# A change to a kernel

A Trainium2 kernel in raw Bass. Each change is traced through the code before it is run; then its result is given, and at the end why.

## The inputs

From the reference program:

~~~python
D_MODEL = 1024
BATCH = 1
SEQ = 2048
DEPTH = 1
DEC_BATCH = 8
DEC_SEQ = 4
PAST_LEN = 16384
PAGE_SIZE = 128
D_MIX = D_MODEL
GROUP_W = D_MIX // 4
N_HEADS = 4
HEAD_K = GROUP_W // N_HEADS
HEAD_V = GROUP_W // N_HEADS
GLA_RANK = 16
GATE_NORM = 16.0
CONV_W = 3
POOL_WINDOWS = (2, 4, 8, 16)
POOL_GROUP = GROUP_W // len(POOL_WINDOWS)
POOL_BUF = max(POOL_WINDOWS) - 1
N_META = 16
CHUNK = 16
EPS = 1e-6
COLS = (('a_q', GROUP_W), ('a_k', GROUP_W), ('a_v', GROUP_W), ('a_lr', GLA_RANK), ('a_z', GROUP_W),
        ('b_b', GROUP_W), ('b_c', GROUP_W), ('b_v', GROUP_W), ('b_z', GROUP_W),
        ('c_q', GROUP_W), ('c_f', GROUP_W), ('c_i', GROUP_W), ('c_z', GROUP_W),
        ('d_v', GROUP_W), ('d_z', GROUP_W))
D_IN = sum(w for _, w in COLS)
kernel_name = 'hymba_gla_conv_hgrn2_pool_step'
F32 = jnp.float32
_drawn_inputs = setup_inputs
def setup_inputs(seed: int = 0) -> dict:
    key = jax.random.key(seed)
    ks = jax.random.split(key, 19)
    def nrm(k, shape, scale):
        return jax.random.normal(k, shape, jnp.float32) * scale
    return {
        'x_prompt': nrm(ks[0], (BATCH, SEQ, D_MODEL), 1.0),
        'x_sample': nrm(ks[1], (DEC_BATCH, DEC_SEQ, D_MODEL), 1.0),
        'state_gla': nrm(ks[2], (DEPTH, DEC_BATCH, N_HEADS, HEAD_K, HEAD_V), 0.5),
        'state_conv': nrm(ks[3], (DEPTH, DEC_BATCH, CONV_W - 1, GROUP_W), 1.0),
        'state_hgrn': nrm(ks[4], (DEPTH, DEC_BATCH, N_HEADS, HEAD_K, HEAD_V), 0.5),
        'state_pool': nrm(ks[5], (DEPTH, DEC_BATCH, POOL_BUF, GROUP_W), 1.0),
        'meta_tokens': nrm(ks[6], (N_META, D_MODEL), 1.0),
        'norm_pre': 1.0 + nrm(ks[7], (DEPTH, D_MODEL), 0.1),
        'norm_post': 1.0 + nrm(ks[8], (DEPTH, D_MODEL), 0.1),
        'w_in': nrm(ks[9], (DEPTH, D_MODEL, D_IN), D_MODEL ** -0.5),
        'gla_w_a2': nrm(ks[10], (DEPTH, GLA_RANK, GROUP_W), GLA_RANK ** -0.5),
        'gla_b_a': nrm(ks[11], (DEPTH, GROUP_W), 0.1),
        'gla_norm': 1.0 + nrm(ks[12], (DEPTH, GROUP_W), 0.1),
        'conv_w': nrm(ks[13], (DEPTH, CONV_W, GROUP_W), CONV_W ** -0.5),
        'hgrn_gamma': nrm(ks[14], (DEPTH, GROUP_W), 1.0),
        'hgrn_norm': 1.0 + nrm(ks[15], (DEPTH, GROUP_W), 0.1),
        'pool_w': nrm(ks[16], (DEPTH, len(POOL_WINDOWS), POOL_GROUP, POOL_GROUP), POOL_GROUP ** -0.5),
        'pool_scale': 1.0 + nrm(ks[17], (DEPTH, GROUP_W), 0.1),
        'w_out': nrm(ks[18], (DEPTH, D_MIX, D_MODEL), D_MIX ** -0.5),
    }
def setup_inputs(seed=0):
    import zlib
    import numpy as np
    out = dict(_drawn_inputs(seed))
    spreads = {}
    factors = {}
    for name, (base, spread) in spreads.items():
        noise = np.random.default_rng([zlib.crc32(name.encode()), seed]).standard_normal(out[name].shape)
        drawn = base * np.exp(spread * noise) if base else spread * noise
        out[name] = __import__('jax').numpy.asarray(drawn.astype(out[name].dtype))
    for name, factor in factors.items():
        out[name] = (out[name] * factor).astype(out[name].dtype)
    return out
~~~

## The kernel

This version passes the check below. Parts that the changes do not touch are left out, as marked.

~~~python
from contextlib import ExitStack
import concourse.bass as bass
from concourse import mybir
F32 = mybir.dt.float32
F16 = mybir.dt.float16
BF16 = mybir.dt.bfloat16
U8 = mybir.dt.uint8
ACT = mybir.ActivationFunctionType
ALU = mybir.AluOpType
D = 1024
KD = D // 128
GW = 256
NCF, NCU = 319, 1080
HK = 64
# ... lines 15 to 19 left out
DB, DS = 8, 4
T0 = META + DB * DS
TT = 256
CH = 128
# ... lines 24 to 28 left out
CS = 1.0 / (SH * SW)
# ... lines 30 to 37 left out
ORDER = ("a_q", "a_k", "c_q", "c_f", "a_v", "c_i", "d_v", "d_z", "a_z", "c_z", "b_b", "b_c", "b_v", "b_z")
AT = {g: n * GW for n, g in enumerate(ORDER)}
NU = 2 * len(ORDER)
NSTAGE = 8
# ... lines 42 to 51 left out
def fill_order():
# ... lines 53 to 65 left out
    fills += [
        (NT, "c_f"), (NT, "a_q"), (NT, "a_k"), (NT, "vi0"), (NT, "c_q"), (NT, "vi1"), (NT, "d_v"), (NT, "d_z"),
        (NT, "po"), (NT, "a_z"), (NT, "b_c"), (NT, "b_v"), (NT, "b_b"), (NT, "tails"), (NT, "b_z"), (NT, "c_z"),
    ]
    return fills
SECTION = dict(A=0, B=2, C=4, D=6)
FILLS = fill_order()
# ... lines 73 to 78 stand in the diff
    lr=1, lab=1, lex=1, llg=1, lls=1, bsc=2,
    q=1, k=1, vi=2,
    zf=1, fab=1, fex=1, flg=1, fls=1, kcs=1, kc=1,
    cqe=1, qab=1, qex=1, qlg=1, qls=1, qsg=1, qc=1,
    gs=24, ge=14, gm=26, sc=24, am=24,
    eq=2, dc=2, ks=2, ke=2, kh=2, qt=2, kt=2, kte=2, up=2, va=2, st=4, o=4,
    sq=2, ns=2, nl=2, nr=2, on=2,
    ud=1, hz=4, wn=4, pd=1, od=1, bc=1, ub=1, cv=6, bb=1,
    zev=4, zab=4, zex=4, zlg=4, zls=4, zsg=4, gz=4, mg=4, mhi=4, mlo=4,
    yp=4, ss=2, yln=2, yr=2, yg=2, yo=2,
    tcp=1, tlc=1,
    xhi=2, xlo=2, hx=32, hl=32,
# ... lines 91 to 97 stand in the diff
    if name in ("tcp", "tlc"):
        return 1 if i == 0 else 2
    if name in ("xhi", "xlo", "hx", "hl"):
        return (i - TURNED) * SIGNALS[name] + k
    if i == 0:
        return k
# ... lines 104 to 109 stand in the diff
    return (0, 5, 2)[min(i, BY_FOUR)]
def at_score(i, br, lv):
# ... lines 112 to 129 left out
def program(nc, a, outs):
    ctx = ExitStack()
    with ctx:
        def sb(name, shape, dt=F32):
            return ctx.enter_context(nc.sbuf_tensor(name, shape, dt))
        def ps(name, cols=512):
            return ctx.enter_context(nc.psum_tensor(name, [128, cols], F32))
        w_hi = sb("w_hi", [128, KD, len(ORDER) * GW], F16)
        w_lo = sb("w_lo", [128, KD, len(ORDER) * GW], F16)
# ... lines 139 to 143 left out
        m_hi = sb("m_hi", [128, KD * TT], F16)
        m_lo = sb("m_lo", [128, KD * TT], F16)
        XIN = sb("xin", [128, D])
# ... lines 147 to 150 left out
        A = sb("A", [128, 8, CH])
# ... lines 152 to 155 left out
        B = [sb(f"B{br}", [128, 2, TT]) for br in range(2)]
        X1, X3, X4 = (sb(f"X{n}", [128, 2, TT + 16]) for n in (1, 3, 4))
# ... lines 158 to 171 left out
        ident, bones, gs = cf32[:, 0:128], cf32[:, 128:256], cf32[:, 256:256 + KD]
# ... lines 173 to 182 left out
        stage = [t[:, 2 * n:2 * n + 2, :].rearrange("p k n -> p (k n)").bitcast(F32)
# ... lines 184 to 201 left out
        A0 = spare[0:T0, 0:192].rearrange("p (q t) -> p q t", q=4)
        B0.append(small(spare, 192))
# ... lines 204 to 209 stand in the diff
            return XRES if i == 0 else G[2][:, :, :].rearrange("p j t -> p (j t)")
        def h_of(i):
            if i == 0:
                return h_first
            return [t[:, :].rearrange("p (k t) -> p k t", k=KD) for t in (H_hi[i % 2], H_lo[i % 2])]
# ... lines 215 to 243 left out
        def eq_of(i, br):
            return ((X3, G[0]) if i else (eq0, G0[1]))[br]
        def ke_of(i, br):
            return ((X4, G[2]) if i else (ke0, G0[0]))[br]
# ... lines 248 to 259 stand in the diff
                return KTS[br][0:rows, :, :]
            t = (X2, G[1])[br]
            return t[0:rows, :, :].rearrange("p c (j n) -> p (c j) n", j=2)
        s = {n: ctx.enter_context(nc.semaphore("s_" + n)) for n in SIGNALS}
        s0 = {n: ctx.enter_context(nc.semaphore("f_" + n)) for n in OWN0}
        s["pj"] = ctx.enter_context(nc.semaphore("s_pj"))
        once = {n: ctx.enter_context(nc.semaphore("o_" + n)) for n in (
            "cf32", "cu8", "a2", "lrw", "tin", "pw", "smp", "zero", "cst", "gs", "wlr", "wlrh", "gp",
            "whi", "wlo", "wohi", "wolo", "ylast", "lsq", "xlast", "sdec", "vx", "su", "sv", "svout", "tl", "sout", "fin", "pd0",
            "act", "dve", "pool")}
        for n in range(NSTAGE):
            once["wld%d" % n] = ctx.enter_context(nc.semaphore("o_wld%d" % n))
        for n in range(4):
            once["wold%d" % n] = ctx.enter_context(nc.semaphore("o_wold%d" % n))
        given, last = {}, {}
        def sem(name, i):
            return (s0 if i == 0 and name in OWN0 else s)[name]
        def at(name, i, k):
            if i == 1 and k == 0 and name in OWN0:
                i, k = 0, FIRST.get(name, SIGNALS[name])
            return sem(name, i), nth(name, i, k)
        def give(eng, name, i, k):
            n = nth(name, i, k) - given.get((name, sem(name, i) is s[name]), 0)
            assert n > 0, (name, i, k)
            given[name, sem(name, i) is s[name]] = nth(name, i, k)
            last[eng.engine] = at(name, i, k)
            return sem(name, i), n
        def give1(eng, name):
            given["o_" + name] = given.get("o_" + name, 0) + 1
            last[eng.engine] = (once[name], given["o_" + name])
            return once[name], 1
        def own(eng):
            return last[eng.engine]
        def filled(i, name):
            return s["pj"], FILL[i, name] + 1
        def bank(i, name):
            return pj[FILL[i, name] % 2]
        block = ctx.enter_context(nc.Block())
# ... lines 298 to 303 stand in the diff
            return op[:, 512:512 + TT] if j else M1[:, 0:TT]
        def pooled_of(i):
            return M1[:, TT:2 * TT]
# ... lines 307 to 324 left out
        def pair(t, T):
            return t[:, 0:2 * T].rearrange("p (j t) -> p j t", j=2)
        @block.sync
        def _(sp):
            def load_x(i, c):
                if i == 0:
                    sp.dma_start(XRES[0:META, :], a["meta_tokens"]).then_inc(sem("xin", i), 16)
                    sp.dma_start(XRES[META:T0, :], a["x_sample"].rearrange("b t d -> (b t) d")).then_inc(sem("xin", i), 16)
# ... lines 333 to 338 stand in the diff
                    sp.wait_ge(once["su"], 4)
                sp.dma_start(XIN[:, :], a["x_prompt"][(i - 1) * TT + c * CH:(i - 1) * TT + c * CH + CH, :]
                             ).then_inc(sem("xin", i), 16)
            def load_res(i, c):
                if i == 0:
                    sp.wait_ge(once["wolo"], 2 * KD)
                    sp.dma_start(XRES[0:META, :], a["meta_tokens"]).then_inc(sem("xre", i), 16)
                    sp.dma_start(XRES[META:T0, :], a["x_sample"].rearrange("b t d -> (b t) d")).then_inc(sem("xre", i), 16)
# ... lines 347 to 357 left out
            def turn_lower(i, c):
                sp.wait_ge(*at("xlo", i, c + 1))
                sp.dma_start_transpose(h_of(i)[1][:, :, c * CH:c * CH + CH], x_halves[1]).then_inc(sem("hl", i), 16)
            def store_y(i, c):
                sp.wait_ge(*at("yo", i, c + 1))
                if i == 0:
                    sp.dma_start(outs["y_sample"].rearrange("b t d -> (b t) d"), XRES[META:T0, :]).then_inc(sem("yst", i), 16)
                    return
                sp.dma_start(outs["y_prompt"][(i - 1) * TT + c * CH:(i - 1) * TT + c * CH + CH, :], XRES[:, :]
# ... lines 367 to 380 stand in the diff
            sp.dma_start(cu8w[:, :], a["c_u8"]).then_inc(once["cu8"], 16)
            for u in range(2, 4):
# ... lines 383 to 391 stand in the diff
            for u in range(NSTAGE, NU):
                unit(u)
            sp.dma_start(outs["pool_sample"][:, 0:POOLB - DS, :], a["state_pool"][:, DS:POOLB, :]).then_inc(once["sout"], 16)
            sp.wait_ge(*at("tlc", 0, 1))
            sp.dma_start(outs["conv_sample"].rearrange("b t c -> (b t) c"), tails_at(0)[0:DB * 2, 0:GW]).then_inc(once["sout"], 16)
            sp.dma_start(outs["pool_sample"][:, POOLB - DS:POOLB, :], tails_at(0)[0:DB * DS, GW:2 * GW]).then_inc(once["sout"], 16)
            load_x(2, 0)
            sp.wait_ge(once["sv"], 4)
            for br, name in enumerate(("gla_sample", "hgrn_sample")):
                sp.dma_start(outs[name].rearrange("p (b j v) -> p b j v", b=DB, j=2), SS[br]).then_inc(once["svout"], 16)
            for u in range(2 * KD):
                n, k, col = u % 4, u // 2, 512 * (u % 2)
# ... lines 404 to 536 left out
            pool.tensor_tensor(Gv[R], Bv[R], mid, ALU.subtract).then_inc(*give(pool, "gs", i, subs_done(i, br, lv) - 1))
            pool.tensor_tensor(Gv[L], mid, Bv[L], ALU.subtract).then_inc(*give(pool, "gs", i, subs_done(i, br, lv)))
# ... lines 539 to 551 left out
            pool.tensor_tensor(Gv[L], Gv[L], Kv[L], ALU.mult).then_inc(*give(pool, "gm", i, mults_done(i, br, lv)))
        def key_exponents(i, br):
# ... lines 554 to 560 stand in the diff
            pool.wait_ge(*own(pool))
            if i == 0:
                pool.tensor_tensor(g[:, :, 0:META], b[:, :, META - 1:META].broadcast_to([128, 2, META]),
                                   b[:, :, 0:META], ALU.subtract).then_inc(*give1(pool, "pool"))
                new = seqs(b, META, DB, DS, 0, DS)
                pool.wait_ge(*own(pool))
                pool.tensor_tensor(seqs(g, META, DB, DS, 0, DS), new[:, :, :, DS - 1:DS].broadcast_to([128, 2, DB, DS]),
                                   new, ALU.subtract).then_inc(*give(pool, "ks", i, br + 1))
                return
            bc = b[:, :, :].rearrange("p j (c t) -> p j c t", c=2)
# ... lines 571 to 670 left out
        def proj(i, name, js=(0, 1)):
            T, NC, C = dims(i)
            (hi, lo), b, col = h_of(i), bank(i, name), AT[name]
            if 0 in js:
                fill_wait(i, name)
# ... lines 676 to 683 stand in the diff
                        m = pe.matmul(b[:, j * T:(j + 1) * T], w[:, k, col + 128 * j:col + 128 * j + 128], h[:, k, :],
                                      start=(n == 0 and k == 0), stop=(n == 2 and k == KD - 1))
            if 1 in js:
                m.then_inc(s["pj"], 1)
        def values_proj(i, c, parts=(0, 1)):
            T, NC, C = dims(i)
            (hi, lo), b, col = h_of(i), bank(i, "vi%d" % c), AT["a_v"]
            if 0 in parts:
                fill_wait(i, "vi%d" % c)
# ... lines 693 to 700 stand in the diff
                    m = pe.matmul(b[0:C, :], h[:, k, c * CH:c * CH + C], w[:, k, col:col + 2 * GW],
                                  start=(n == 0), stop=(n == 23))
# ... lines 703 to 733 left out
        def transpose_x(i, c):
# ... lines 735 to 740 left out
            elif i >= 2:
                pe.wait_ge(*at("yo", i - 2, dims(i - 2)[1]))
            elif i == 1:
                pe.wait_ge(*at("hlo", 0, 2))
# ... lines 745 to 751 stand in the diff
            n = at_score(i, br, lv)
            if n or i:
# ... lines 754 to 760 left out
            if i >= BY_FOUR and lv > 0:
                keys, queries = g_four(i, br, lv)
                for c in range(2):
                    for j in range(2):
                        for hh in range(2):
                            for u in range(2):
                                n, col = 2 * c + u, (2 * c + j) * 128
# ... lines 768 to 773 left out
            for c in range(NC):
                for j in range(2):
                    for hh in range(2):
# ... lines 777 to 780 left out
                        else:
                            for u in range(2):
                                L = half(g, hh)[:, j, c * CH + 64 * u:c * CH + 64 * u + 64]
                                R = L.rearrange("p (b w) -> p b w", w=2 * h)[:, :, h:2 * h]
                                col = (2 * c + j) * 128
# ... lines 786 to 801 left out
        def last_scores(i, br):
            keys, queries = g_last(i, br)
            q, k = q_of(i, br), k_of(i, br)
            for c in range(dims(i)[1]):
                for j in range(2):
                    if i == 0:
                        for hh in range(2):
                            col = 256 * j
# ... lines 810 to 816 left out
                    col = (2 * c + j) * 128
# ... lines 818 to 867 left out
        def recall(i, br):
            T, NC, C = dims(i)
            pe.wait_ge(*at("qt", i, br + 1))
            if i == 0:
# ... lines 872 to 879 left out
                m.then_inc(sem("o", i), 1)
                return
            for c in range(NC):
                pe.wait_ge(*at("st", i, 2 * br + c))
                for j in range(2):
                    for hh in range(2):
                        m = pe.matmul(half(M0, hh)[:, j * TT + c * CH:j * TT + c * CH + C], half(S[br][c], hh)[:, j, :],
                                      half(Q[br], hh)[:, j, c * CH:c * CH + C], start=False, stop=True, skip_group_check=True)
# ... lines 888 to 893 stand in the diff
            if i == 0:
                pe.wait_ge(once["pw"], 16)
# ... lines 896 to 911 left out
        def head_sums(i, br):
# ... lines 913 to 917 left out
            X = x_of(i, "AC"[br])
# ... lines 919 to 1223 left out
        def evac(i, name, out, sem, k, scale=CS):
            T, NC, C = dims(i)
            act.wait_ge(*filled(i, name))
            act.activation(out[:, :, 0:T], pair(bank(i, name), T), ACT.Copy, scale=scale).then_inc(*give(act, sem, i, k))
        def sample_values(n):
            br, j = n // 2, n % 2
            act.wait_ge(*at("vi", 0, 1))
            if n:
                act.wait_ge(once["su"], n)
            else:
                act.wait_ge(*at("xt", 1, 4))
            v = VI0[:, 0, GW * br + 128 * j:GW * br + 128 * j + 128].rearrange("p (h v) -> p h v", h=2)
            for b in range(DB):
# ... lines 1237 to 1246 stand in the diff
            act.wait_ge(once["wold%d" % n], 16 * (u // 4 + 1))
            act.activation(wo_hi[:, k, col:col + 512], wo_stage[n], ACT.Copy, scale=SW).then_inc(*give1(act, "wohi"))
        def x_norm(i, c):
            T, NC, C = dims(i)
            act.wait_ge(*at("xin", i, 16 * (c + 1) if i else 32))
            if i >= TURNED and c == 0:
                act.wait_ge(*at("yst", i - 2, 32))
            elif i >= TURNED:
                act.wait_ge(*at("hx", i, 16))
            elif i > 1 and c == 0:
                act.wait_ge(*at("up", i - 1, 1))
            elif i > 1:
# ... lines 1259 to 1265 stand in the diff
                           bias=cst[0:C, (i >= TURNED):(i >= TURNED) + 1]).then_inc(*give(act, "rln", i, c + 1))
            act.wait_ge(*own(act))
            act.activation(rms_of(i, c), rms_of(i, c), ACT.Exp, scale=-0.5).then_inc(*give(act, "rs", i, c + 1))
        def x_upper(i, c):
            act.wait_ge(*own(act))
            act.activation(x_halves[0], XIN[:, :], ACT.Copy, scale=rms_of(i, c)).then_inc(*give(act, "xhi", i, c + 1))
# ... lines 1272 to 1342 left out
        def level_exp(i, br, lv):
# ... lines 1344 to 1349 left out
            if i >= BY_FOUR and lv > 0:
                keys, queries = g_four(i, br, lv)
                for n, v in ((1, queries), (0, blocks(keys, FOURS[lv])[:, :, 0:3])):
                    act.wait_ge(*at("gs", i, subs_done(i, br, lv) - n))
                    act.activation(v, v, ACT.Exp, scale=SCALE[br]).then_inc(*give(act, "ge", i, exps_done(i, br, lv) - n))
                return
            g = g_of(i, br, lv)[:, :, :]
            act.wait_ge(*at("gs", i, subs_done(i, br, lv)))
            act.activation(g, g, ACT.Exp, scale=SCALE[br]).then_inc(*give(act, "ge", i, exps_done(i, br, lv)))
        def decays(i, br):
# ... lines 1360 to 1368 stand in the diff
            act.activation(eq_of(i, br)[:, :, 0:T], b_of(i, br)[:, :, 0:T], ACT.Exp, scale=SCALE[br]).then_inc(*give(act, "eq", i, br + 1))
            ends = B0[br][:, :, META - 1:T0:DS] if i == 0 else B[br][:, :, CH - 1:TT:CH]
            if i == 1:
                act.wait_ge(once["sdec"], 2 * (br + 1))
            if i:
                act.wait_ge(*at("st", i - 1, dims(i - 1)[1] * (br + 1)))
            act.activation(dec[br][:, :, 0:9 if i == 0 else 2], ends, ACT.Exp, scale=SCALE[br]).then_inc(*give(act, "dc", i, br + 1))
        def key_decays(i, br):
# ... lines 1377 to 1379 left out
            act.activation(g, g, ACT.Exp, scale=SCALE[br]).then_inc(*give(act, "ke", i, br + 1))
        def keys_out(i, br):
# ... lines 1382 to 1385 left out
            act.wait_ge(*own(act))
            act.activation(keys_of(i, br, C), M1[0:C, 0:256 * NC].rearrange("p (n k) -> p n k", k=128),
# ... lines 1388 to 1400 stand in the diff
                                   P[:, j, META:T0].rearrange("p (b w) -> p b w", w=DS), ACT.Copy, scale=CS)
            m.then_inc(*give(act, "ud", i, 1))
        def square(i, br):
            T, NC, C = dims(i)
            act.wait_ge(*at("o", i, NC * (br + 1)))
            if i and br == 0:
                act.wait_ge(*filled(i, "po"))
# ... lines 1408 to 1411 left out
        def inv_rms(i, br):
            T, NC, C = dims(i)
            act.wait_ge(*at("ns", i, br + 1))
            X = x_of(i, "AC"[br])[:, :, 0:T]
# ... lines 1416 to 1420 left out
            else:
                act.activation(X, M1[:, :].rearrange("p (j t) -> p j t", j=2)[:, :, 0:T], ACT.Ln,
                               scale=1.0 / HK, bias=cst[:, 0:1]).then_inc(*give(act, "nl", i, br + 1))
            act.wait_ge(*own(act))
            act.activation(X, X, ACT.Exp, scale=-0.5).then_inc(*give(act, "nr", i, br + 1))
        def gate_in(i, g):
            n = place(i, g)
            if g == "D":
                act.wait_ge(*at("hz", i, 2))
            elif g == "B":
                act.wait_ge(*at("cv", i, 6))
                act.wait_ge(*at("hz", i, 4))
                if i == 0:
# ... lines 1434 to 1440 stand in the diff
            act.wait_ge(*at("zab", i, n + 1))
            act.activation(E, E, ACT.Exp, scale=-1.0).then_inc(*give(act, "zex", i, n + 1))
            act.wait_ge(*own(act))
            act.activation(E, E, ACT.Ln, bias=1.0).then_inc(*give(act, "zlg", i, n + 1))
        def gate_sigmoid(i, g):
            T, NC, C = dims(i)
            n, E = place(i, g), e_of(i)[:, :, 0:T]
            act.wait_ge(*at("zls", i, n + 1))
            act.activation(E, E, ACT.Exp).then_inc(*give(act, "zsg", i, n + 1))
        def mix_hi(i, g):
            T, NC, C = dims(i)
            n, k = place(i, g), SECTION[g]
            act.wait_ge(*at("mg", i, n + 1))
            if n == 0 and i == 1:
                act.wait_ge(once["svout"], 16 * 2)
            elif n == 0 and i:
                act.wait_ge(*at("yp", i - 1, 4))
# ... lines 1458 to 1464 stand in the diff
            if c == 0 and i:
# ... lines 1466 to 1468 left out
            if i == 0:
                act.wait_ge(*at("gz", 1, 1))
            act.wait_ge(*own(act))
            act.activation(junk[0:C, :], op[0:C, :], ACT.Square, scale=OS,
                           accum_out=sy[0:C, c:c + 1]).then_inc(*give(act, "ss", i, c + 1))
# ... lines 1474 to 1478 left out
        def last_norm(c):
            for n in range(2):
# ... lines 1481 to 1484 left out
                act.activation(junk[:, 0:512], (SC[n][:, :] if c else op[:, 512 * n:512 * n + 512]), ACT.Square, scale=OS,
                               accum_out=sy[:, 2 + 2 * c + n:3 + 2 * c + n]).then_inc(*give1(act, "lsq"))
# ... lines 1487 to 1511 left out
        def _(_act):
# ... lines 1513 to 1769 left out
            mix_hi(NT, "B")
            gate_log(NT, "C")
            inv_rms(NT, 1)
            gate_sigmoid(NT, "C")
            mix_hi(NT, "C")
# ... lines 1775 to 1784 stand in the diff
            n, k, col = u % 4, u // 2, 512 * (u % 2)
            dve.wait_ge(once["wohi"], u + 1)
            dve.scalar_tensor_tensor(wo_lo[:, k, col:col + 512], wo_stage[n], SW, wo_hi[:, k, col:col + 512], ALU.mult,
                                     ALU.subtract).then_inc(*give1(dve, "wolo"))
        def x_scale(i, c):
            if i >= TURNED:
# ... lines 1791 to 1797 stand in the diff
            if c == 1:
                dve.wait_ge(*at("hl", i, 16))
            dve.scalar_tensor_tensor(x_halves[1], XIN[:, :], rms_of(i, c), x_halves[0], ALU.mult, ALU.subtract
# ... lines 1801 to 1869 left out
        def copy_scores(i, br, lv):
# ... lines 1871 to 1881 left out
            elif i >= BY_FOUR:
# ... lines 1883 to 1887 left out
                for a_ in range(3):
                    cols = slice((0, 3, 5)[a_] * w, (3, 5, 6)[a_] * w)
# ... lines 1890 to 1952 left out
        def sample_decay(br):
            dve.wait_ge(*at("o", 0, br + 1))
            dve.wait_ge(*at("dc", 0, br + 1))
            for j in range(2):
                Sv = SS[br][:, :, j, :]
                dve.tensor_tensor(Sv, Sv, dec[br][:, j, 1:9].unsqueeze(2).broadcast_to([128, DB, HK]),
                                  ALU.mult).then_inc(*give1(dve, "sdec"))
        def sample_add(n):
            br, j = n // 2, n % 2
            Sv = SS[br][:, :, j, :]
            dve.wait_ge(once["su"], n + 1)
            dve.wait_ge(*own(dve))
            dve.tensor_tensor(Sv, Sv, op[:, 512 * (n % 2):512 * (n % 2) + 512].rearrange("p (b v) -> p b v", b=DB),
# ... lines 1966 to 1971 stand in the diff
                dve.wait_ge(*at("tcp", 0, 1))
                dve.memset(X1[:, :, 0:POOLB], 0.0).then_inc(*give1(dve, "dve"))
                dve.memset(X1[:, :, POOLB + META:32], 0.0).then_inc(*give1(dve, "dve"))
                for j in range(2):
                    m = dve.tensor_copy(seqs(X1, 32, DB, POOLB + DS, 0, POOLB)[:, j], TD[:, j, :, :])
                m.then_inc(*give(dve, "hz", i, 1))
            else:
                dve.tensor_copy(X1[:, :, 0:POOLB], tailD[:, :, :]).then_inc(*give(dve, "hz", i, 1))
# ... lines 1980 to 1983 left out
            dve.tensor_tensor(X3[:, :, 1:L], X1[:, :, 1:L], X1[:, :, 0:L - 1], ALU.add).then_inc(*give(dve, "wn", i, 1))
            dve.wait_ge(*own(dve))
            dve.tensor_tensor(X4[:, :, 3:L], X3[:, :, 3:L], X3[:, :, 1:L - 2], ALU.add).then_inc(*give(dve, "wn", i, 2))
            dve.wait_ge(*own(dve))
            dve.tensor_tensor(X3[:, 1, 7:L], X4[:, 1, 7:L], X4[:, 1, 3:L - 4], ALU.add).then_inc(*give(dve, "wn", i, 3))
            dve.wait_ge(*own(dve))
            dve.tensor_tensor(X4[:, 1, 15:L], X3[:, 1, 15:L], X3[:, 1, 7:L - 8], ALU.add).then_inc(*give(dve, "wn", i, 4))
# ... lines 1991 to 1995 left out
                    dve.tensor_tensor(out[:, 0:m], win[:, 0:m], half(rcnt, hh)[:, j, :], ALU.mult).then_inc(*give1(dve, "pd0"))
# ... lines 1997 to 2002 left out
            if i == 0:
# ... lines 2004 to 2006 left out
                m.then_inc(*give1(dve, "tl"))
            else:
                dve.wait_ge(*own(dve))
            dve.tensor_copy(tailD[:, :, :], X1[:, :, META:META + POOLB] if i == 0 else X1[:, :, T:T + POOLB]
# ... lines 2011 to 2016 stand in the diff
                dve.tensor_scalar(X4[:, 0, 0:T], bank(i, "po")[:, 0:T], vec[:, V_PS, 0:1], None, ALU.mult)
                for hh in range(2):
                    m = dve.tensor_scalar(half(X4, hh)[:, 1, 0:T], half(pooled_of(i), 1 - hh), half(vec, hh)[:, V_PS, 1:2], None,
                                          ALU.mult)
                m.then_inc(*give(dve, "od", i, 1))
                return
            for j in range(2):
                m = dve.tensor_scalar(X4[:, j, 0:T], bank(i, "po")[:, j * T:(j + 1) * T], vec[:, V_PS, j:j + 1], None, ALU.mult)
# ... lines 2025 to 2030 stand in the diff
            if i == 0:
                dve.memset(X1[:, :, 0:2], 0.0).then_inc(*give1(dve, "dve"))
                dve.tensor_copy(seqs(X1, 18, DB, 2 + DS, 0, 2), TB[:, :, :, :]).then_inc(*give(dve, "hz", i, 3))
            else:
                dve.tensor_copy(X1[:, :, 0:2], tailB[:, :, :]).then_inc(*give(dve, "hz", i, 3))
            dve.wait_ge(*filled(i, "b_v"))
            dve.wait_ge(*at("bc", i, 1))
# ... lines 2038 to 2046 left out
                dve.scalar_tensor_tensor(X1[:, :, 2:2 + T], P, CS, X4[:, :, 0:T], ALU.mult, ALU.mult).then_inc(*give(dve, "ub", i, 1))
            for n in range(3):
                dve.wait_ge(*own(dve))
                for j in range(2):
                    w = vec[:, V_CW + n, j:j + 1]
                    if n == 0:
                        dve.tensor_scalar(X4[:, j, 0:L - 2], X1[:, j, 0:L - 2], w, None, ALU.mult
                                          ).then_inc(*give(dve, "cv", i, j + 1))
                    else:
                        dve.scalar_tensor_tensor(X4[:, j, 0:L - 2], X1[:, j, n:L - 2 + n], w, X4[:, j, 0:L - 2], ALU.mult, ALU.add
                                                 ).then_inc(*give(dve, "cv", i, 2 * n + j + 1))
            if i == 0:
                dve.tensor_copy(tl[:, :, 0:16].rearrange("p j (b w) -> p j b w", w=2), seqs(X1, 18, DB, 2 + DS, 4, 6)
                                ).then_inc(*give1(dve, "tl"))
# ... lines 2061 to 2066 stand in the diff
            if i == 0:
                dve.scalar_tensor_tensor(X4[:, :, 0:META], P[:, :, 0:META], CS, X4[:, :, 0:META], ALU.mult, ALU.mult
                                         ).then_inc(*give1(dve, "dve"))
# ... lines 2070 to 2074 left out
            else:
                dve.scalar_tensor_tensor(X4[:, :, 0:T], P, CS, X4[:, :, 0:T], ALU.mult, ALU.mult).then_inc(*give(dve, "bb", i, 1))
        def normalise(i, br):
            T, NC, C = dims(i)
            dve.wait_ge(*at("nr", i, br + 1))
            for j in range(2):
                X = x_of(i, "AC"[br])[:, j, 0:T]
                m = dve.scalar_tensor_tensor(X, M0[:, j * TT:j * TT + T], vec[:, V_G + br, j:j + 1], X, ALU.mult, ALU.mult)
# ... lines 2083 to 2088 stand in the diff
                dve.wait_ge(*at("ssx", i + 1, n // 2 + 1))
            elif i and g == "D":
                dve.wait_ge(*at("ss", i - 1, 2))
            if i == 1 and g == "A":
                dve.wait_ge(*at("ss", 0, 1))
            dve.wait_ge(*own(dve))
# ... lines 2095 to 2105 stand in the diff
            dve.tensor_tensor(X1[:, :, 0:T], X1[:, :, 0:T], e_of(i)[:, :, 0:T], ALU.mult).then_inc(*give(dve, "gz", i, n + 1))
            dve.wait_ge(*own(dve))
            dve.tensor_tensor(X, X, X1[:, :, 0:T], ALU.mult).then_inc(*give(dve, "mg", i, n + 1))
        def mix_lo(i, g):
            T, NC, C = dims(i)
            n, k = place(i, g), SECTION[g]
            dve.wait_ge(*at("mhi", i, n + 1))
# ... lines 2113 to 2126 left out
        def last_gain(c):
            for n in range(2):
                dve.wait_ge(once["lsq"], 2 * c + n + 1)
                cols = slice(512 * n, 512 * n + 512)
                b = SC[n][:, :] if c else op[:, cols]
                dve.tensor_tensor(scaled[c][:, cols], b, gpost[:, cols], ALU.mult).then_inc(*give1(dve, "dve"))
        def last_out(c):
# ... lines 2134 to 2140 left out
            for n in range(2):
                cols = slice(512 * n, 512 * n + 512)
# ... lines 2143 to 2146 left out
            dve.tensor_scalar(gpost[:, :], gpost[:, :], OS, None, ALU.mult).then_inc(*give1(dve, "gs"))
# ... lines 2148 to 2152 left out
            dve.tensor_scalar(gs, gs, SW, None, ALU.mult).then_inc(*give1(dve, "gs"))
# ... lines 2154 to 2159 left out
            dve.tensor_tensor(w_lr[:, :, RANK:2 * RANK], lr_stage, w_lr[:, :, 0:RANK], ALU.subtract).then_inc(*give1(dve, "wlr"))
# ... lines 2161 to 2439 left out
def kernel(**inputs):
# ... lines 2441 to 2445 left out
    def add(name, x):
        arrays["in_" + name] = x
        aps[name] = nc.dram_tensor("in_" + name, x.shape, mybir.dt.from_np(x.dtype), kind="ExternalInput").ap()
    for name in _INS:
        x = np.ascontiguousarray(inputs[name])
        if name not in ("x_sample", "meta_tokens"):
            x = x[0]
# ... lines 2453 to 2461 stand in the diff
        add(name, np.ascontiguousarray(s).reshape(128, -1))
    ident, heads, rcnt, seqm, u8 = constants()
    rows = [np.asarray(inputs[name])[0].reshape(-1, GW) for name in ("gla_norm", "hgrn_norm", "pool_scale", "conv_w")]
    f32 = np.zeros((128, NCF), np.float32)
# ... lines 2466 to 2484 left out
~~~

## The check

Each version is built for the chip and then run in the instruction-level simulator with its race detector on. The run must end, and the outputs must be finite and agree with the reference within bounds. A version can fail by a data race, a semaphore race, a deadlock, NaN or inf, wrong values, a read of memory that it has not written, or a refusal by the build. The simulator fills memory that was never written with NaN and refuses most reads of bytes that still belong to an earlier tile. The race detector takes semaphore waits and drains, with what follows from them, as order. Queue order serves between TensorE's matmuls and transposes, except in the row-tile case below; on another engine it does not order a compute instruction's write after an earlier compute instruction's read, whatever the distance. It also counts as data races, when nothing orders them, two engines on one PSUM bank and 32-partition quadrant, reads included; two matmuls from different row tiles of one tiling mode into one bank and quadrant; and two Pool instructions in which different Q7 cores both read or both write the same 16 partitions, the cores being counted from each operand's start partition. A wait on an engine's compute instruction covers its earlier compute instructions. Most reads of SBUF or PSUM bytes last written under another tensor's name are refused, padding included.

## Change 1, to the kernel above

~~~diff
--- before.py
+++ after.py
@@ -73,6 +73,7 @@
 FILL = {f: n for n, f in enumerate(FILLS)}
 LB0 = 2 + META + DB * (2 + DS)
 LD0 = 32 + DB * (POOLB + DS)
+TL0 = 192
 SIGNALS = dict(
     xin=32, xre=32, yst=32,
     ssx=2, rln=2, rs=2, xn=2, xt=4, hhi=4, hlo=4,
@@ -91,7 +92,8 @@
 )
 FIRST = dict(yst=16, ssx=1, rln=1, rs=1, xn=1, xt=2, hhi=2, hlo=2, vi=1, gs=4, ge=4, gm=6, sc=4, am=4,
              st=2, o=2, yp=2, ss=1, yln=1, yr=1, yg=1, yo=1)
-OWN0 = ("xin", "bsc", "gs")
+OWN0 = ("xin", "bsc", "gs", "ud", "hz", "wn", "pd", "od", "bc", "ub", "cv", "bb",
+        "zev", "zab", "zex", "zlg", "zls", "zsg", "gz", "mg", "mhi", "mlo")
 TURNED = 3
 FEWER = dict(sc=12, am=12)
 def nth(name, i, k):
@@ -104,6 +106,10 @@
     if name in FEWER and i >= BY_FOUR:
         return FIRST[name] + (BY_FOUR - 1) * SIGNALS[name] + (i - BY_FOUR) * FEWER[name] + k
     return (0 if name in OWN0 else FIRST.get(name, SIGNALS[name])) + (i - 1) * SIGNALS[name] + k
+def converted(u):
+    return 2 * u + 2 if u < 4 else u + 5
+def needed(col):
+    return 8 + 8 * ((col + 2 * GW) // (4 * GW))
 def dims(i):
     return (T0, 1, T0) if i == 0 else (TT, 2, CH)
 def levels(i):
@@ -204,6 +210,9 @@
         TD = spare[:, 288:528].rearrange("p (j b w) -> p j b w", j=2, b=DB)
         G0 = [small(XRES, n) for n in (0, 96, 192, 896)]
         eq0, ke0, E0, tl, XA0, XC0 = (small(XRES, n) for n in (288, 384, 512, 608, 704, 800))
+        first = [stage[6].rearrange("p k n -> p (k n)")[:, n:n + 2 * TL0].rearrange("p (j t) -> p j t", j=2) for n in (0, 2 * TL0)]
+        first.append(stage[7].rearrange("p k n -> p (k n)")[:, 0:2 * TL0].rearrange("p (j t) -> p j t", j=2))
+        x_late = m_hi[:, :].bitcast(F32)
         junk = X2[:, :, :].rearrange("p j t -> p (j t)").bitcast(BF16)
         x_halves = [XRES[:, 512 * n:512 * n + 512].bitcast(F16) for n in range(2)]
         def tails_at(i):
@@ -248,12 +257,18 @@
         def e_of(i):
             return X2 if i else E0
         def x_of(i, g):
-            if g in "DB":
-                return X4
-            return X3 if i else dict(A=XA0, C=XC0)[g]
+            if i == 0:
+                return dict(A=XA0, C=XC0, D=first[2], B=first[2])[g]
+            return X4 if g in "DB" else X3
+        def z_of(i):
+            return X1 if i else first[0]
+        def win_of(i):
+            return (X3, X4) if i else (first[1], first[2])
         def rms_of(i, c):
             return sx[:, c:c + 1] if i else sx[0:T0, 2:3]
-        def xin_of(i):
+        def xin_of(i, c):
+            if i == 1 and c == 1:
+                return x_late
             return XIN if i else XRES
         def keys_of(i, br, rows):
             if i == 0:
@@ -298,6 +313,8 @@
         dve, act, pool, pe = nc.vector, nc.scalar, nc.gpsimd, nc.tensor
         def half(t, hh):
             return t[64 * hh:64 * hh + 64]
+        def quad(u):
+            return (u - 4) % KD, 2 * GW + 4 * GW * ((u - 4) // KD)
         def crossed(i):
             return BY_FOUR <= i < NT
         def sums_of(j):
@@ -333,6 +350,9 @@
                     return
                 if c == 0 and i > 1:
                     sp.wait_ge(*(at("xt", i - 1, 4) if i <= TURNED else at("xlo", i - 1, 2)))
+                elif c == 1 and i == 1:
+                    sp.dma_start(x_late, a["x_prompt"][CH:TT, :]).then_inc(sem("xin", i), 16)
+                    return
                 elif c == 1:
                     sp.wait_ge(*(at("xt", i, 2) if i < TURNED else at("xlo", i, 1)))
                 if c == 0 and i == 2:
@@ -367,14 +387,15 @@
                              ).then_inc(sem("yst", i), 16)
             def unit(u):
                 if u >= NSTAGE:
-                    sp.wait_ge(once["whi"], 2 * (u - NSTAGE + 1))
-                    sp.wait_ge(once["wlo"], 2 * (u - NSTAGE + 1))
+                    sp.wait_ge(once["whi"], converted(u - NSTAGE))
+                    sp.wait_ge(once["wlo"], converted(u - NSTAGE))
                 sp.dma_start(stage[u % NSTAGE], a["w_units"][u].rearrange("p (k n) -> p k n", k=2)
                              ).then_inc(once["wld%d" % (u % NSTAGE)], 16)
             load_x(0, 0)
             sp.dma_start(cf32[:, :], a["c_f32"]).then_inc(once["cf32"], 16)
             sp.dma_start(lr_stage, a["w_lr"].rearrange("p (k n) -> p k n", k=KD)).then_inc(once["lrw"], 16)
             load_x(1, 0)
+            load_x(1, 1)
             for u in range(0, 2):
                 unit(u)
             sp.dma_start(a2[:, :], a["a2"]).then_inc(once["a2"], 16)
@@ -383,9 +404,9 @@
                 unit(u)
             sp.dma_start(tin[0:DB * POOLB, 0:GW], a["state_pool"].rearrange("b t c -> (b t) c")).then_inc(once["tin"], 16)
             sp.dma_start(tin[0:DB * 2, GW:2 * GW], a["state_conv"].rearrange("b t c -> (b t) c")).then_inc(once["tin"], 16)
-            load_x(1, 1)
             for u in range(4, NSTAGE):
                 unit(u)
+            sp.wait_ge(*at("xt", 1, 4))
             for br, name in enumerate(("state_gla", "state_hgrn")):
                 sp.dma_start(SS[br], a[name].rearrange("p (b j v) -> p b j v", b=DB, j=2)).then_inc(once["smp"], 16)
             sp.dma_start(pw[:, :, :], a["c_pw"]).then_inc(once["pw"], 16)
@@ -554,7 +575,9 @@
             g, b = ke_of(i, br), b_of(i, br)
             pool.wait_ge(*at("bsc", i, br + 1))
             if br == 0:
-                if i > 0:
+                if i == 1:
+                    pool.wait_ge(*at("tcp", 0, 1))
+                elif i > 1:
                     pool.wait_ge(*at("mlo", i - 1, place(i - 1, "B") + 1))
             else:
                 pool.wait_ge(*at("sc", i, 2 * (at_score(i, 1, 1 if i >= BY_FOUR else 4) if i else 0) + 2))
@@ -676,8 +699,8 @@
             if i <= 1 and 0 in js:
                 pe.wait_ge(*at("hhi", i, 2 * NC))
                 pe.wait_ge(*at("hlo", i, 2 * NC))
-                pe.wait_ge(once["whi"], 8 * (col // (2 * GW) + 1))
-                pe.wait_ge(once["wlo"], 8 * (col // (2 * GW) + 1))
+                pe.wait_ge(once["whi"], needed(col))
+                pe.wait_ge(once["wlo"], needed(col))
             for j in js:
                 for n, (w, h) in enumerate(((w_hi, hi), (w_hi, lo), (w_lo, hi))):
                     for k in range(KD):
@@ -693,8 +716,8 @@
             if i <= 1 and 0 in parts:
                 pe.wait_ge(*at("hhi", i, 2 * NC))
                 pe.wait_ge(*at("hlo", i, 2 * NC))
-                pe.wait_ge(once["whi"], 24)
-                pe.wait_ge(once["wlo"], 24)
+                pe.wait_ge(once["whi"], needed(col))
+                pe.wait_ge(once["wlo"], needed(col))
             todo = [(h, w, k) for h, w in ((hi, w_hi), (hi, w_lo), (lo, w_hi)) for k in range(KD)]
             for n, (h, w, k) in enumerate(todo):
                 if n // 12 in parts:
@@ -745,7 +768,7 @@
             for n in range(2):
                 for k in range(4):
                     m = pe.transpose(op[:, 512 * n + 128 * k:512 * n + 128 * k + C],
-                                     xin_of(i)[0:C, 128 * (4 * n + k):128 * (4 * n + k) + 128], ident[0:C, 0:C])
+                                     xin_of(i, c)[0:C, 128 * (4 * n + k):128 * (4 * n + k) + 128], ident[0:C, 0:C])
                 m.then_inc(sem("xt", i), 1)
         def scores(i, br, lv):
             T, NC, C = dims(i)
@@ -888,6 +911,7 @@
                 m.then_inc(sem("o", i), 1)
         def pool_product(i):
             T, NC, C = dims(i)
+            X3 = win_of(i)[0]
             b = bank(i, "po")
             fill_wait(i, "po")
             pe.wait_ge(*at("pd", i, 1))
@@ -1237,10 +1261,15 @@
                 m = act.activation(own_vs[:, :, b, :], v, ACT.Copy, scale=seqm[:, b + 1:b + 2])
             m.then_inc(*give1(act, "vx"))
         def upper(u):
-            g, k = u // 4, 2 * (u % 4)
+            k = 2 * u
             act.wait_ge(once["wld%d" % (u % NSTAGE)], 16 * (u // NSTAGE + 1))
+            if u >= 4:
+                k, col = quad(u)
+                act.activation(w_hi[:, k, col:col + 4 * GW], stage[u % NSTAGE].rearrange("p k n -> p (k n)"), ACT.Copy,
+                               scale=gs[:, k:k + 1]).then_inc(*give1(act, "whi"))
+                return
             for n in range(2):
-                act.activation(w_hi[:, k + n, 2 * GW * g:2 * GW * (g + 1)], stage[u % NSTAGE][:, n, :], ACT.Copy,
+                act.activation(w_hi[:, k + n, 0:2 * GW], stage[u % NSTAGE][:, n, :], ACT.Copy,
                                scale=gs[:, k + n:k + n + 1]).then_inc(*give1(act, "whi"))
         def w_out_upper(u):
             n, k, col = u % 4, u // 2, 512 * (u % 2)
@@ -1259,7 +1288,7 @@
                 act.wait_ge(*at("gz", i - 1, 2))
             act.wait_ge(*own(act))
             squares = x_halves[0].bitcast(BF16) if i >= TURNED else junk
-            act.activation(squares[0:C, :], xin_of(i)[0:C, :], ACT.Square, accum_out=rms_of(i, c)).then_inc(*give(act, "ssx", i, c + 1))
+            act.activation(squares[0:C, :], xin_of(i, c)[0:C, :], ACT.Square, accum_out=rms_of(i, c)).then_inc(*give(act, "ssx", i, c + 1))
             act.wait_ge(*own(act))
             k = 1.0 / (SH * SH) if i >= TURNED else 1.0
             act.activation(rms_of(i, c), rms_of(i, c), ACT.Ln, scale=k / D,
@@ -1360,9 +1389,7 @@
             T, NC, C = dims(i)
             act.wait_ge(*at("bsc", i, br + 1))
             if br == 0:
-                if i == 1:
-                    act.wait_ge(*filled(0, "po"))
-                elif i:
+                if i > 1:
                     act.wait_ge(*at("mlo", i - 1, 4))
             else:
                 act.wait_ge(*at("sc", i, 2 * (at_score(i, 1, LAST) if i else 0) + 2))
@@ -1388,13 +1415,17 @@
                            ACT.Copy).then_inc(*give(act, "kte", i, br + 1))
         def pooling_values(i):
             T, NC, C = dims(i)
+            X1 = z_of(i)
             P = pair(bank(i, "d_v"), T)
             act.wait_ge(*filled(i, "d_v"))
             if i:
-                act.wait_ge(*at("mg", i - 1, 4))
+                if i > 1:
+                    act.wait_ge(*at("mg", i - 1, 4))
+                else:
+                    act.wait_ge(once["wlr"], 2)
                 act.activation(X1[:, :, POOLB:POOLB + T], P, ACT.Copy, scale=CS).then_inc(*give(act, "ud", i, 1))
                 return
-            act.wait_ge(once["wlr"], 2)
+            act.wait_ge(once["wlo"], converted(23))
             act.activation(X1[:, :, POOLB:POOLB + META], P[:, :, 0:META], ACT.Copy, scale=CS).then_inc(*give1(act, "act"))
             for j in range(2):
                 m = act.activation(seqs(X1, 32, DB, POOLB + DS, POOLB, POOLB + DS)[:, j],
@@ -1434,7 +1465,7 @@
                     act.wait_ge(once["tl"], 2)
             else:
                 act.wait_ge(*at("mg", i, n))
-            evac(i, g.lower() + "_z", X1, "zev", n + 1)
+            evac(i, g.lower() + "_z", z_of(i), "zev", n + 1)
         def gate_log(i, g):
             T, NC, C = dims(i)
             n, E = place(i, g), e_of(i)[:, :, 0:T]
@@ -1458,7 +1489,7 @@
             act.activation(m_of(i)[0][:, k:k + 2, :], x_of(i, g)[:, :, 0:T], ACT.Copy).then_inc(*give(act, "mhi", i, n + 1))
         def conv_gate(i):
             act.wait_ge(*at("mlo", i, 1))
-            evac(i, "b_c", X4, "bc", 1)
+            evac(i, "b_c", win_of(i)[1], "bc", 1)
         def y_norm(i, c):
             T, NC, C = dims(i)
             act.wait_ge(*at("yp", i, 2 * (c + 1)))
@@ -1775,10 +1806,16 @@
             last_norm(0)
             last_norm(1)
         def lower(u):
-            g, k = u // 4, 2 * (u % 4)
-            dve.wait_ge(once["whi"], 2 * u + 2)
+            k = 2 * u
+            dve.wait_ge(once["whi"], converted(u))
+            if u >= 4:
+                k, col = quad(u)
+                dve.scalar_tensor_tensor(w_lo[:, k, col:col + 4 * GW], stage[u % NSTAGE].rearrange("p k n -> p (k n)"),
+                                         gs[:, k:k + 1], w_hi[:, k, col:col + 4 * GW], ALU.mult, ALU.subtract
+                                         ).then_inc(*give1(dve, "wlo"))
+                return
             for n in range(2):
-                col = slice(2 * GW * g, 2 * GW * (g + 1))
+                col = slice(0, 2 * GW)
                 dve.scalar_tensor_tensor(w_lo[:, k + n, col], stage[u % NSTAGE][:, n, :], gs[:, k + n:k + n + 1],
                                          w_hi[:, k + n, col], ALU.mult, ALU.subtract).then_inc(*give1(dve, "wlo"))
         def w_out_lower(u):
@@ -1791,7 +1828,7 @@
                 return
             T, NC, C = dims(i)
             dve.wait_ge(*at("rs", i, c + 1))
-            X = xin_of(i)[0:C, :]
+            X = xin_of(i, c)[0:C, :]
             dve.tensor_scalar(X, X, rms_of(i, c), SH, ALU.mult, ALU.mult).then_inc(*give(dve, "xn", i, c + 1))
         def x_lower(i, c):
             dve.wait_ge(*at("xhi", i, c + 1))
@@ -1966,6 +2003,8 @@
                               ALU.add).then_inc(*give1(dve, "sv"))
         def pooling(i):
             T, NC, C = dims(i)
+            X1 = z_of(i)
+            X3, X4 = win_of(i)
             L = LD0 if i == 0 else T + POOLB
             dve.wait_ge(*own(dve))
             if i == 0:
@@ -2011,6 +2050,7 @@
                             ).then_inc(*give(dve, "hz", i, 2))
         def pool_out(i):
             T, NC, C = dims(i)
+            X4 = win_of(i)[1]
             dve.wait_ge(*filled(i, "po"))
             dve.wait_ge(*own(dve))
             if crossed(i):
@@ -2025,6 +2065,8 @@
             m.then_inc(*give(dve, "od", i, 1))
         def convolution(i):
             T, NC, C = dims(i)
+            X1 = z_of(i)
+            X4 = win_of(i)[1]
             L = LB0 if i == 0 else T + 2
             P = pair(bank(i, "b_v"), T)
             dve.wait_ge(*own(dve))
@@ -2061,6 +2103,7 @@
             dve.tensor_copy(tailB[:, :, :], X1[:, :, META:META + 2] if i == 0 else X1[:, :, T:T + 2]).then_inc(*give(dve, "hz", i, 4))
         def conv_out(i):
             T, NC, C = dims(i)
+            X4 = win_of(i)[1]
             P = pair(bank(i, "b_b"), T)
             dve.wait_ge(*filled(i, "b_b"))
             dve.wait_ge(*own(dve))
@@ -2083,6 +2126,7 @@
             m.then_inc(*give(dve, "on", i, br + 1))
         def gate_abs(i, g):
             T, NC, C = dims(i)
+            X1 = z_of(i)
             n, z = place(i, g), X1[:, :, 0:T]
             dve.wait_ge(*at("zev", i, n + 1))
             if i and g in "DB" and i + 1 < TURNED:
@@ -2095,11 +2139,13 @@
             dve.scalar_tensor_tensor(e_of(i)[:, :, 0:T], z, -1.0, z, ALU.mult, ALU.max).then_inc(*give(dve, "zab", i, n + 1))
         def gate_min(i, g):
             T, NC, C = dims(i)
+            X1 = z_of(i)
             n, E = place(i, g), e_of(i)[:, :, 0:T]
             dve.wait_ge(*at("zlg", i, n + 1))
             dve.scalar_tensor_tensor(E, X1[:, :, 0:T], 0.0, E, ALU.min, ALU.subtract).then_inc(*give(dve, "zls", i, n + 1))
         def gate(i, g):
             T, NC, C = dims(i)
+            X1 = z_of(i)
             n, X = place(i, g), x_of(i, g)[:, :, 0:T]
             dve.wait_ge(*at("zsg", i, n + 1))
             dve.wait_ge(*own(dve))
@@ -2453,9 +2499,10 @@
         add(name, x)
     w = np.asarray(inputs["w_in"])[0].reshape(KD, 128, -1)
     cols = [w[:, :, COL[name]:COL[name] + GW] for name in ORDER]
-    pairs = [np.concatenate(cols[2 * g:2 * g + 2], axis=2) for g in range(NU // 4)]
-    add("w_units", np.stack([np.ascontiguousarray(pairs[u // 4][2 * (u % 4):2 * (u % 4) + 2].transpose(1, 0, 2)).reshape(128, -1)
-                             for u in range(NU)]))
+    pair = np.concatenate(cols[0:2], axis=2)
+    quads = [np.concatenate(cols[4 * g + 2:4 * g + 6], axis=2) for g in range(3)]
+    add("w_units", np.stack([np.ascontiguousarray(pair[2 * u:2 * u + 2].transpose(1, 0, 2)).reshape(128, -1) for u in range(4)]
+                            + [np.ascontiguousarray(quads[u // KD][u % KD]) for u in range(NU - 4)]))
     add("w_lr", np.ascontiguousarray(w[:, :, COL["a_lr"]:COL["a_lr"] + RANK].transpose(1, 0, 2)).reshape(128, -1))
     for name in ("state_gla", "state_hgrn"):
         s = np.asarray(inputs[name])[0].reshape(DB, 2, 2, HK, HK).transpose(2, 3, 0, 1, 4)
~~~

### Trace

1. Hunks in diff order.
- `TL0 = 192` added.
- `OWN0` gains 19 names, which get their own tile 0 semaphores. `converted` and `needed` give new `whi`/`wlo` counts.
- `first` gives three views in `stage[6]` and `stage[7]`; `x_late` is `m_hi` read as F32.
- `x_of`, `z_of`, `win_of` and `xin_of(i, c)` choose buffers per tile. `quad(u)` gives k and column.
- `load_x(1, 1)` goes to `x_late` with no wait; it is issued right after `load_x(1, 0)`.
- `unit` waits change. SP waits for `xt` (1, 4) before the `SS` loads.
- `key_exponents` and `decays` change their i == 1 waits.
- `proj` and `values_proj` use `needed`; `transpose_x`, `x_norm` and `x_scale` use `xin_of(i, c)`; `pool_product` reads `win_of`.
- `upper`, `lower` and the host's `w_units` change to one k by 1024 columns for u >= 4.
- `pooling_values`, pooling, convolution and gates use the new views.

2. Sizes. `LD0` = 32 + 8 * 19 = 184, below 192. A stage holds 2 * 512 = 1024 F32 (`upper` indexes it `[:, n, :]` over 512 columns). `first[0]` and `first[1]` take columns 0 to 768 of stage 6; `first[2]` takes 384 of stage 7. `m_hi` has 2048 F16, so `x_late` is [128, 1024]. All fit.

3. Weight counts. u = 0 gives `converted` 2, u = 3 gives 8, u = 4 gives 9, u = 23 gives 28, u = 27 gives 32. `upper` increments twice for u < 4 and once after, so the totals agree. Do the column waits agree? `a_k` at 256: 8. `c_q` at 512: 16, quad 0 complete. `a_v` at 1024: 16, and its 512 columns end at 1536. `d_v` at 1536: 24. `c_z` at 2304: 24, ending at 2560. `b_b` at 2560: 32. `quad(4)` = (0, 512), `quad(12)` = (0, 1536), `quad(27)` = (7, 2560). The host's `quads[u // KD][u % KD]`, with u counted from unit 4, matches.

4. Reuse of stages 6 and 7. Their last weights are u = 22 and 23. `pooling_values(0)` waits `wlo` >= 28, which is `lower(23)`, and `lower` waits `whi`; the ACT reads are covered as well. Whether `upper(20)` to `upper(23)` precede `pooling_values(0)` on ACT lies in left-out lines.

5. Semaphore renumbering. For i = 1, `nth` now starts at 0 for the new names, and `at(name, 1, 0)` maps to the end of tile 0, so `at("mg", 1, 0)` is tile 0's value 4. `give` keys its running count by which semaphore is used, so n = 1 for the first tile 1 step. There are roughly 110 tile semaphores and 44 one-time ones, under the 256 on the core, of which some are reserved. The renumbering is consistent.

6. Does the `SS` load overwrite `x_late` too early, if `SS` lies in `m_hi`? `sp.wait_ge(*at("xt", 1, 4))` closes it. The transposes follow `xn`, which waits `rs`, which follows `ssx`, so every reader of `x_late` is done. Whether PE and ACT reach those steps before needing units 8 and up is in left-out program lines.

7. Removed waits. `X3` and `X4` of tile 0 moved into `first`, so the old `filled(0, "po")` and `mlo` waits lose their printed object. `X4` gains `tcp` (0, 1), and `X1` in tile 1 keeps `wlr` >= 2. Other holders of these buffers are not printed.

8. The moved load. SP now executes, with nothing between:
`load_x(1, 0)`: c == 0 and i == 1 match no wait, so the DMA into `XIN` issues with `.then_inc(sem("xin", 1), 16)`.
`load_x(1, 1)`: the branch `elif c == 1 and i == 1` issues the DMA into `x_late` with `.then_inc(sem("xin", i), 16)` and returns.
Both use `s["xin"]`, since `sem` picks `s0` only for i == 0. The memory is disjoint, but is the semaphore unambiguous?

9. The waiter is `x_norm(1, 0)`: `act.wait_ge(*at("xin", i, 16 * (c + 1) if i else 32))`. For i = 1, c = 0, `nth` gives 0 + 0 + 16, so ACT waits `s["xin"]` >= 16. In the version before, the second load waited for `at("xt", 1, 2)`, which follows chunk 0's norm, scaling and transposes, so only the first DMA could supply those 16. That wait is now bypassed.

10. Does SP's queue order close this? The Trainium skill's page "DMA: Bandwidth & Descriptors" says a DMA's 16 comes from up to 16 SDMA engines that finish independently, completion is not FIFO per issuing engine, and two DMAs in flight on one semaphore can meet a wait with the later one's increments, leaving partitions of the earlier one stale. For instance, 15 engines finish the first load, one finishes its share of the second before the last share of the first, and the count is 16 with `XIN` partly unlanded. Nothing printed makes ACT wait for 32 at c = 0, and no wait lies between the two issues. The suspicion holds.

11. Comparison with other shared semaphores. Tile 0's `xin` has two loads in flight, but its wait is for the full 32. Weight units use one semaphore per stage slot and reissue only after conversion. Tile 1's `xin` is the printed case where an intermediate count is waited for with two loads outstanding. Tile 2's first load waits for `xt` (1, 4), so it adds no third party.

12. Weighing. The earliest fault is the wait for 16 on `s["xin"]`, which either DMA's increments can meet. It sits at the start of the run on any schedule, because both issues are adjacent and have no waits. The same gap could also be reported as unordered access to `XIN`, but its root is the ambiguous semaphore. A deadlock from hidden placement of the `upper` calls or of `transpose_x(1, 1)` is only possible. The forecast is a semaphore race on tile 1's `xin`.

Verdict before the run: it fails with a semaphore race (chance of passing: 7 in 100).

### Result

The version failed with a semaphore race.

~~~text
SemaphoreRace: Activation (I-10442) waits for semaphore $100 s_xin >= 16, which can be met by SP (I-56) (incremented it to 16) and also by SP (I-57) (incremented it to 32): on hardware the wait may pass after either.
~~~

## Trying a fix

Steps 8 to 10 found this: I-56 and I-57 are the two tile 1 loads, I-10442 is `x_norm(1, 0)`, and $100 is `s_xin`. Its wait must count both loads, 32. A second semaphore would also serve but would shift every later `xin` count.

~~~diff
--- before.py
+++ after.py
@@ -1278,5 +1278,5 @@
         def x_norm(i, c):
             T, NC, C = dims(i)
-            act.wait_ge(*at("xin", i, 16 * (c + 1) if i else 32))
+            act.wait_ge(*at("xin", i, 16 * (c + 1) if i > 1 else 32))
             if i >= TURNED and c == 0:
                 act.wait_ge(*at("yst", i - 2, 32))
~~~

Tile 1 now waits for 32 in both chunks, which only both full loads can supply. The next load on `s_xin`, for tile 2, waits for `xt` (1, 4), so it is ordered after both waits, and no count moves. The second load has no wait of its own, so no deadlock is added. The remaining risk is a hidden fault in the moved buffers: `first` in stages 6 and 7, or the dropped waits on `X3` and `X4`. Chance of passing: 69 in 100.

The patched version passed the check.

The pass confirms that the race is gone and that no further fault shows in the check; the patched version was not run on a chip. The patch cures the fault but adds more order than needed: `x_norm(1, 0)` now also waits for the `x_late` load, which it does not read, and gives up their overlap. The early issue of both loads stays. A semaphore of its own for the `x_late` load would let `x_norm(1, 0)` go on waiting for its own load alone, but the later `xin` counts would then have to be lowered by 16.

## Why change 1 failed

A wait that two unordered increments can meet is a race, and SP's queue order does not settle which load met it. The Trainium skill's page "DMA: Bandwidth & Descriptors" reports stale partitions on trn2 from this arrangement, so the fault could show on a chip: ACT could square `XIN` before all of it has landed. Before the change, SP's wait for `xt` (1, 2) kept the second load behind the first chunk's transposes.

The trace in hindsight. The forecast was right, and by the real cause. Steps 8 to 10 decided it, and they hold. The recount agrees: 19 names added to `OWN0`, `LD0` 184, `converted(27)` 32, `needed(2560)` 32, and 44 one-time semaphores. Steps 4, 6 and 7 rested partly on left-out program lines. The patched version keeps the moved buffers, the weight counts and the removed waits, so under this check those doubts close, as does the possible deadlock in step 12.

To carry over. When a DMA is moved ahead of a wait that kept it behind an earlier DMA on the same semaphore, look for a wait on the intermediate count. With both in flight, the full sum, or a semaphore for each, shows that the first has landed.
